# A change to a kernel

A Trainium2 kernel in raw Bass. Each change is traced through the code before it is run; then its result is given, and at the end why.

## The inputs

From the reference program:

~~~python
D_MODEL = 1024
BATCH = 1
SEQ = 512
DEPTH = 1
N_META = 16
EPS = 1e-6
D_FF = 2816
MLA_HEADS = 8
MLA_Q_RANK = 256
MLA_KV_RANK = 128
MLA_NOPE = 64
MLA_ROPE = 32
MLA_V = 64
ROPE_THETA = 10000.0
Q_BLOCK = 128
GDN_HEADS = 8
GDN_DK = 64
GDN_DV = 64
CONV_K = 4
CHUNK = 64
SPLITS = (MLA_Q_RANK, MLA_KV_RANK, MLA_ROPE,
          GDN_HEADS * GDN_DK, GDN_HEADS * GDN_DK, GDN_HEADS * GDN_DV,
          GDN_HEADS, GDN_HEADS, GDN_HEADS * GDN_DV,
          D_MODEL, D_MODEL)
D_IN = sum(SPLITS)
GDN_CONV_CH = 2 * GDN_HEADS * GDN_DK + GDN_HEADS * GDN_DV
HEAD_DIM = 64
D_MIX = D_MODEL
A_HEADS = D_MIX // 2 // HEAD_DIM
A_KV = A_HEADS // 4
B_HEADS = D_MIX // 2 // HEAD_DIM
B_KV = B_HEADS // 4
D_A = A_HEADS * HEAD_DIM
D_B = B_HEADS * HEAD_DIM
KV_A = A_KV * HEAD_DIM
KV_B = B_KV * HEAD_DIM
N_HEADS_TOTAL = A_HEADS + B_HEADS
SWA_WINDOW = 128
ATTN_BLOCK = 128
CMP_LEN = 32
CMP_STRIDE = 16
CMP_HIDDEN = 256
SEL_LEN = 64
SEL_TOPK = 16
NSA_WINDOW = 512
NSA_Q_CHUNK = 32
def setup_inputs(seed=0):
    out = dict(first_inputs(seed))
    for name, value in second_inputs(seed + 1).items():
        if name != "x":
            out[name + "_2"] = value
    return out
def setup_inputs(seed=0):
    import zlib
    import numpy as np
    out = dict(_drawn_inputs(seed))
    spreads = {}
    factors = {'ffn1_norm': 5.821,
     'mix_norm': 4.563,
     'q_norm': 8.0,
     'kv_norm': 8.0,
     'gdn_norm': 7.908,
     'ffn2_norm': 7.483,
     'final_norm': 2.902,
     'b_ada_2': 8.0,
     'norm_gain_2': 5.818,
     'b_nsa_gate_2': 8.0,
     'q_gain_a_2': 8.0,
     'k_gain_a_2': 8.0,
     'sinks_2': 49.783,
     'q_gain_b_2': 8.0,
     'k_gain_cmp_2': 8.0,
     'k_gain_sel_2': 8.0,
     'k_gain_win_2': 8.0,
     'cmp_pos_k_2': 8.0,
     'cmp_pos_v_2': 3.282,
     'w_cmp_k1_2': 5.766,
     'w_cmp_k2_2': 5.322,
     'rel_bias_2': 4.322}
    for name, (base, spread) in spreads.items():
        noise = np.random.default_rng([zlib.crc32(name.encode()), seed]).standard_normal(out[name].shape)
        drawn = base * np.exp(spread * noise) if base else spread * noise
        out[name] = __import__('jax').numpy.asarray(drawn.astype(out[name].dtype))
    for name, factor in factors.items():
        out[name] = (out[name] * factor).astype(out[name].dtype)
    return out
~~~

## The kernel

This version passes the check below. Parts that the changes do not touch are left out, as marked.

~~~python
import math
from contextlib import ExitStack
import numpy as np
import concourse.bass as bass
from concourse import mybir
P = 128
D_MODEL, SEQ, N_META, D_FF = 1024, 512, 16, 2816
EPS = 1e-6
KD = D_MODEL // P
T1 = N_META + SEQ
HT = T1 // 2
NH = 8
FJ = D_FF // P
FH = FJ // 2
QT = SEQ // P
CH = 64
NCH = (T1 + 48) // CH
PAD = NCH * CH - T1
NU = 4 * NCH
# ... lines 20 to 22 left out
LEVELS = 6
# ... lines 24 to 42 left out
for _name, _c in [("ffn1", 8), ("mix", 8), ("ffn2", 8), ("fin", 8), ("ng2", 8), ("qn", 2), ("kvn", 1),
                  ("gdn", 1), ("conv", 48), ("qa", 1), ("qb", 1), ("ka", 1), ("ks", 1), ("kw", 1),
                  ("kc", 1), ("bada", 24), ("dtb", 1), ("alog", 1), ("sink", 8), ("bg", 24),
                  ("posk", 16), ("posv", 16)]:
    COLS[_name] = _n
    _n += _c
NCOLS = _n
TABS = {}
# ... lines 51 to 57 stand in the diff
NTAB = _n
GROUPS = 4 + 3 * QT
def build(nc, io):
    f32, f32r = mybir.dt.float32, mybir.dt.float32r
    ALU, ACT, AX = mybir.AluOpType, mybir.ActivationFunctionType, mybir.AxisListType
# ... lines 63 to 84 left out
    TAB = place("TAB", [P, NTAB])
# ... lines 86 to 107 left out
    RSTD, SQ, _ = region(a_u, ("RSTD", [P, T1], f32), ("SQ", [P, KD, T1], f32))
    _, _, GH, GL, TANH, SILU, GF, ADA, SILUC, JUNK, SILUT, _ = region(
# ... lines 110 to 113 left out
    GHS, GLS, _ = region(a_u + size([P, T1]) + size([P, 48]), ("GHS", [P, FH, SEQ], f32r), ("GLS", [P, FH, SEQ], f32r))
    REV = TAB[0:16, TABS["oh"]:TABS["oh"] + 383]
    NROW = NCH * CH
# ... lines 117 to 119 left out
    RQ, RK, _ = region(a_u + 8 * size([P, T1]) + size([P, 3, T1]), ("RQ", [P, T1], f32), ("RK", [P, T1], f32))
    ROT, a_rot = region(a_u + 4 * size([P, T1]), ("ROT", [P, 4, SEQ], f32))
    KROT = PR
    QH, KH, a_qk = region(arena, ("QH", [96, NH, SEQ], f32), ("KH", [96, NH, T1], f32))
    assert a_qk <= a_u
    VM, PB1, PTS1, PTM, PM, ZERO, DSB1, OTF1, NM1, RS1, RI1, NMF1, a_at1 = region(
# ... lines 126 to 129 left out
    CHM, _ = region(a_qk, ("CHM", [P, 2, P], f32r))
    RW, GPA, a_rw = region(a_at1, ("RW", [P, 3, NROW], f32), ("GPA", [P, 5, NU], f32))
# ... lines 132 to 134 left out
    GSQ, _ = region(a_tr - size([P, 8, T1]), ("GSQ", [P, 8, T1], f32))
    TR, a_prc = region(a_tr, ("TR", [40, 4, NROW], f32))
    EU, _ = region(a_tr, ("EU", U3, f32))
    PRC, GPB, _ = region(a_prc, ("PRC", [P, 12, NROW], f32), ("GPB", [P, NU], f32))
    CT1 = TAB[:, TABS["cos"]:TABS["cos"] + 2 * T1].rearrange("p (a b) -> p a b", a=2)
# ... lines 140 to 145 left out
    VTANH, _ = region(arena + 2 * size(U3), ("VTANH", [P, 4, T1], f32))
# ... lines 147 to 150 left out
    VN, _ = region(a_qk + 3 * size(U3), ("VN", [P, 2, 4, CH], f32))
    UL2, UH2, _ = region(a_prc + 12 * size([P, NROW]) - 2 * size([P, KD, SEQ]), ("UL2", [P, KD, SEQ], f32r),
                         ("UH2", [P, KD, SEQ], f32r))
    GOH, GOL, OSQ, OR, ZT, _ = region(
# ... lines 155 to 164 left out
    XP, _ = region(a_oc - size([P, QT, SEQ]), ("XP", [P, 2, 16, 64], f32))
    HTN, HCT, _ = region(a_oc, ("HTN", [P, 256], f32), ("HCT", [P, 256], f32))
    CPT, _ = region(a_oc, ("CPT", [NCMP, 2, NH, P], f32))
# ... lines 168 to 171 left out
    KSQ, KRS, _ = region(a_psq, ("KSQ", [P, 32], f32), ("KRS", [P, 32], f32))
    PSQ, PRS = (TAB[:, TABS[x]:TABS[x] + 2 * SEQ].rearrange("p (a b) -> p a b", a=2) for x in ("cos", "lvl"))
    CPB, _ = region(a_v, ("CPB", [P, 4 * NH, NCMP], f32))
    YH, YL, _ = region(arena, ("YH", [P, KD, SEQ], f32r), ("YL", [P, KD, SEQ], f32r))
# ... lines 176 to 178 left out
    OB, YF, _ = region(a_v, ("OB", [P, SEQ], f32), ("YF", [P, SEQ], f32))
    DSB = KEEP[:, 0:SEQ]
    PS = ctx.enter_context(nc.psum_tensor("PS", [P, 8, 512], f32))
# ... lines 182 to 184 left out
    def col(name, k=0, n=1):
        return COL[:, COLS[name] + k:COLS[name] + k + n]
    IDENT, ONES, BONES = tab("ident"), tab("ones"), tab("bones")
# ... lines 188 to 231 left out
    uq_ps, q_act, kn_ps, k_act, kr_rdy, rot_rdy, kr_in = (sem(x) for x in (
        "q_tile_in_psum", "q_nope_copied", "k_tile_in_psum", "k_nope_copied", "k_rope_ready", "q_rope_read", "k_rope_products"))
    s_ps, max_rdy, exp_rdy = sem("scores_in_psum"), sem("max_ready"), sem("exp_ready")
# ... lines 235 to 237 left out
    cv_m, cv_c, cv_t, cv_s = sem("conv_taps_added"), sem("conv_done"), sem("conv_tanh"), sem("conv_silu")
    l_sq, l_ss, l_r = sem("qk_conv_squared"), sem("qk_conv_summed"), sem("qk_conv_logs")
    gt_a, gt_d = sem("gate_scalar_steps"), sem("gate_vector_steps")
# ... lines 241 to 243 left out
    gp_ps, gp_ev, gp_x = sem("per_token_in_psum"), sem("per_token_read"), sem("per_token_exp")
# ... lines 245 to 268 left out
    kv_rdy, row_st, kx_ld, qx_ld, px_d = (sem(x) for x in (
        "key_or_value_copied", "gate_rows_stored", "k_rows_spread",
        "q_rows_spread", "exponents_shifted"))
    pc_rdy1, ri_rdy, den_ps, den_rdy, ob_rdy, far_rdy = (sem(x) for x in (
# ... lines 273 to 289 left out
        after = chunk_width(ORDER[at_ + 1], 0) if at_ + 1 < len(ORDER) else 0
# ... lines 291 to 329 left out
    R8, A8, B8 = slice(32, 32 + NH), slice(64, 64 + NH), slice(96, 96 + NH)
# ... lines 331 to 346 left out
    LATENT = [dict(g=g, qi=QT - 1 - g, j=j, w=P * (QT - g), n=N_META + P * (QT - g), last=j == 3)
# ... lines 348 to 358 left out
    def _(sp):
# ... lines 360 to 364 left out
        sp.dma_start(TAB[:, 0:TABS["cos"]], io["tabs"][:, 0:TABS["cos"]]).then_inc(ones_ld, 16)
        def load(name):
            def body(n, j, turn, slot, nxt):
# ... lines 368 to 373 left out
                src = io[name][j] if name != "mg" else io["mg"][j, :, 0:w]
                sp.dma_start(RAW[:, slot, 0:w], src).then_inc(raw_ld[slot], 16)
                if isinstance(n, int) and n == 1:
                    sp.dma_start(RELB[:, :], io["rel"]).then_inc(tab_ld, 16)
                    sp.dma_start(TAB[:, TABS["cos"]:], io["tabs"][:, TABS["cos"]:]).then_inc(tab_ld, 16)
            return body
        def spread_rows():
            sp.wait_ge(gt_d, 6)
            sp.dma_start(io["rows"][0], RW[B8, 0, :]).then_inc(row_st, 16)
            sp.dma_start(io["rows"][1], RW[A8, 1, :]).then_inc(row_st, 16)
# ... lines 384 to 389 left out
                                 bass.AP(io["rows"].tensor, (NH * i + p) * NROW, [[0, CH], [2 * NROW, 4], [1, NROW]]))\
# ... lines 391 to 400 left out
        for j in range(4):
            sp.wait_ge(evac, n0 + j + 1)
            sp.dma_start(io["out"][2 * j:2 * j + 2].rearrange("k p t -> p k t"),
                         H[:, 2 * j:2 * j + 2, N_META:T1]).then_inc(out_st, 16)
        sp.wait_ge(out_st, 64)
    @block.gpsimd
    def _(pool):
# ... lines 408 to 414 left out
                pool.dma_start(ADA[:, s, :], io["ada"][2 * i + s]).then_inc(ada_ld[s], 16)
        pool.wait_ge(rev_rdy, 1)
        pool.wait_ge(mm_done, START["uq"])
        pool.dma_start(io["rev"][:, :, 0:383], REV.unsqueeze(1).to_broadcast([16, P, 383]))\
# ... lines 419 to 435 stand in the diff
        pool.dma_start(W1K[:, :, :], io["w1k"]).then_inc(w1_ld, 16)
        pool.dma_start(W2C[:, :, :, :], io["w2"]).then_inc(w1_ld, 16)
        pool.wait_ge(rev_st, 32)
        pool.wait_ge(hc_ps, 1)
# ... lines 440 to 444 left out
    def _(pe):
        mm = nc.tensor.matmul
        def mm3(out, slot, c, hi, lo, first, last, w=P):
# ... lines 448 to 573 left out
        for b, (a, m) in enumerate(spans(0, T1)):
            for g in range(4):
                for i in range(2):
                    last = mm(PS[32 + 32 * i:40 + 32 * i, 4 + b, 0:m], tab("hs", NH * g, NH * (g + 1)),
# ... lines 578 to 580 left out
        pe.wait_ge(rot_rdy, 1)
# ... lines 582 to 585 left out
        pe.wait_ge(l_r, 2)
        for t in (0, 1):
            up_query(t)
        pe.wait_ge(kv_rdy, 2)
        up_key(2, 2)
# ... lines 591 to 609 stand in the diff
        def qk_products(b):
            for r in range(UB):
                u = b * UB + r
                for p in range(2):
                    rows = slice(CH * p, CH * (p + 1))
                    def bank(i):
                        return PS[rows, 4 * (b % 2) + i, r * CH:(r + 1) * CH]
                    i64 = TAB[rows, TABS["i64"]:TABS["i64"] + CH]
# ... lines 618 to 621 left out
        def latent_attention():
            n = len(LATENT)
            for i in range(n + 3):
                if i < n:
                    x, s = LATENT[i], i % 2
                    if i == WIDE:
                        pe.wait_ge(exp_rdy, 2 * WIDE - 1)
                    elif i > WIDE:
                        pe.wait_ge(exp_rdy, 2 * (i - 1))
                    for p in range(2):
                        h = x["j"] + 4 * p
                        if 0 < i < WIDE:
                            pe.wait_ge(exp_rdy, 2 * (i - 1) + p + 1)
                        q = QH[0:96, h, P * x["qi"]:P * (x["qi"] + 1)]
                        for k0, k1 in ((0, min(x["n"], SEQ)), (SEQ, x["n"])):
                            if k1 > k0:
                                last = mm(scores(i, p, k0, k1), q, KH[0:96, h, k0:k1], start=True, stop=True)
# ... lines 639 to 652 stand in the diff
                    x, s = LATENT[i - 2], i % 2
# ... lines 654 to 660 stand in the diff
                            last = nc.tensor.transpose(PS[:, 4 + p, t * P:(t + 1) * P],
# ... lines 662 to 668 stand in the diff
                                                IDENT)
                if i == n + 1:
                    qk_products(0)
                if 0 <= i - 3 < n:
# ... lines 673 to 680 stand in the diff
                        mm(PS[:, 6, :], ZERO[:, :], ZERO[:, :].unsqueeze(1).to_broadcast([P, 4, P]), start=True,
                           stop=False)
                    for t in range(x["qi"] + 1):
                        for p in range(2):
                            h = x["j"] + 4 * p
# ... lines 686 to 693 left out
                if 0 <= i - 2 < n and LATENT[i - 2]["last"]:
                    g = LATENT[i - 2]["g"]
# ... lines 696 to 702 left out
        def pair_attention():
            n = len(PAIRS)
            for i in range(n + 3):
                if i < n:
                    x, s = PAIRS[i], i % 2
                    if i >= 2:
                        pe.wait_ge(exp_rdy, U0 + 2 * (i - 1))
# ... lines 710 to 720 left out
                if 0 <= i - 2 < n:
                    x, s = PAIRS[i - 2], i % 2
                    for p in range(2):
                        pe.wait_ge(exp_rdy, U0 + 2 * (i - 2) + p + 1)
                        if i >= 3:
                            pe.wait_ge((pt_rdy, pc_rdy1)[p], I0 + i - 2)
# ... lines 727 to 730 left out
                if 0 <= i - 2 < n and PAIRS[i - 2]["last"]:
# ... lines 732 to 735 left out
                    for j in range(4):
                        for p in range(2):
                            f = RI2[:, NH * g + 2 * j + p:NH * g + 2 * j + p + 1].to_broadcast([P, CH])
                            last = mm(PS[CH * p:CH * (p + 1), 7, P * j:P * (j + 1)], f, IDENT, start=True, stop=True)
                    last.then_inc(den_ps, 1)
                if 0 <= i - 3 < n:
                    x, s = PAIRS[i - 3], (i - 3) % 2
                    pe.wait_ge(pt_rdy, I0 + i - 2)
                    pe.wait_ge(pc_rdy1, I0 + i - 2)
# ... lines 745 to 747 left out
                    for t in range(tiles_):
                        for p in range(2):
                            rows = slice(CH * p, CH * (p + 1))
                            v = VT[:, x["first"] + t, P * x["b"] + CH * p:P * x["b"] + CH * (p + 1)]
                            last = mm(PS[rows, 6, P * x["j"]:P * (x["j"] + 1)], v,
# ... lines 753 to 760 stand in the diff
        pe.wait_ge(pt_rdy, len(LATENT))
        pe.wait_ge(pc_rdy1, len(LATENT))
        pe.wait_ge(o_free, QT)
        for b in range(1, NB):
# ... lines 765 to 768 left out
        for b in range(NB):
            if b >= 2:
                pe.wait_ge(vb_rdy, b - 1)
            for r in range(UB):
                u = b * UB + r
                for p in range(2):
                    rows = slice(CH * p, CH * (p + 1))
# ... lines 776 to 779 left out
        for g in range(NB // SIDE):
            for lv in range(LEVELS):
# ... lines 782 to 796 left out
                for x in range(SIDE if lv else 0):
                    b = SIDE * g + x
                    pe.wait_ge(ab_rdy, SIDE * ((LEVELS - 1) * g + lv - 1) + x + 1)
# ... lines 800 to 811 left out
            for x in range(SIDE):
                b = SIDE * g + x
                pe.wait_ge(t_rdy, SIDE * (LEVELS * (g + 1) - 1) + x + 1)
# ... lines 815 to 1025 left out
    def _(act):
        A = nc.scalar.activation
# ... lines 1028 to 1036 left out
        def rstd(out, sums, d, scale=1.0, eps=0):
# ... lines 1038 to 1041 left out
        def row_factors(v):
            c0, w = NORMS[v]
            act.wait_ge(ss_done, TURN[v])
            if v == 0:
                r = RSTD[:, :].rearrange("p (b e n) -> p e b n", b=2, e=2)
                for e in range(2):
                    last = A(r[:, e, :, :], PS[:, e:4:2, e * HT:e * HT + T1 // 4], ACT.Ln, bias=CST[:, 0:1],
                             scale=1.0 / D_MODEL)
                chain(last)
                A(RSTD[:, :], RSTD[:, :], ACT.Exp, scale=-0.5).then_inc(rstd_rdy, 1)
# ... lines 1052 to 1057 left out
        def ffn(f, c0, w):
            for half in range(2):
                m0 = f * FJ + half * FH - START[f"f{f + 1}u{half}"]
                def up(n, j, turn, slot, nxt):
# ... lines 1062 to 1069 left out
                    A(TANH[:, slot, 0:w], SILU[:, slot, 0:w], ACT.Tanh, scale=0.5).then_inc(tanh_rdy, 1)
                    act.wait_ge(gf_rdy, q + 1)
                    A(hidden(f)[0][:, j, 0:w], GF[:, slot, 0:w], ACT.Copy).then_inc(gh_rdy, 1)
# ... lines 1073 to 1090 left out
        A(first_half(WHI, 0), first_half(RAW, 0), ACT.Copy).then_inc(hi_rdy, 1)
# ... lines 1092 to 1094 left out
        A(first_half(WHI, 1), first_half(RAW, 1), ACT.Copy).then_inc(hi_rdy, 1)
# ... lines 1096 to 1102 left out
        A(SILUT[:, :], SILUC[:, :], ACT.Tanh, scale=0.5).then_inc(ct_rdy, 1)
        ready_for_rstd()
        ffn(0, 0, T1)
        def conv_tanh(c):
            for t in (2 * c - 4, 2 * c - 3):
                act.wait_ge(cv_c, t + 1)
                if t >= 2:
                    act.wait_ge(cv_s, t - 1)
                A(CTT[:, t % 2, :], CT[:, t % 2, :], ACT.Tanh, scale=0.5).then_inc(cv_t, 1)
        def conv_squares(c):
            t = 2 * c - 4
            act.wait_ge(cv_s, t + 2)
            A(GSQ[:, t:t + 2, :], PRC[:, t:t + 2, PAD:], ACT.Square).then_inc(l_sq, 2)
        def latents(j):
# ... lines 1117 to 1120 left out
            if j == 4:
                act.wait_ge(gt_d, 1)
                A(TR[R8, 2:4, :], TR[R8, 2:4, :], ACT.Exp).then_inc(gt_a, 1)
                A(CST[R8, 2:3], COL[R8, COLS["alog"]:COLS["alog"] + 1], ACT.Exp).then_inc(gt_a, 1)
                act.wait_ge(gt_a, 2)
                A(TR[R8, 2:4, :], TR[R8, 2:4, :], ACT.Ln, bias=1.0).then_inc(gt_a, 1)
# ... lines 1127 to 1130 left out
            if j == 5:
                act.wait_ge(c_f, 1)
                A(CHI[:, :, :], CF[:, :, :], ACT.Copy).then_inc(c_hi, 1)
# ... lines 1134 to 1146 left out
        for h in range(NH):
            A(KH[CH:96, h, :], KROT[CH:96, 0, :], ACT.Copy).then_inc(kr_rdy, 1)
        conv_squares(5)
        scale = -float(96) ** -0.5
        def copy_query(i, t):
            act.wait_ge(uq_ps, 4 + i + 1)
            for p in range(2):
                A(QH[0:CH, 2 * t + p, :], PS[CH * p:CH * (p + 1), 4 + t, 0:SEQ], ACT.Copy,
                  scale=scale).then_inc(q_act, 1)
        def copy_key(i, t, b):
            act.wait_ge(kn_ps, i)
            for p in range(2):
                A(halves(KH[0:CH, 2 * t + p, :]), PS[CH * p:CH * (p + 1), b:b + 2, 0:HT], ACT.Copy).then_inc(k_act, 1)
        copy_query(0, 2)
        copy_query(1, 3)
        chain(A(CST[:, 3:4], EPS_AP, ACT.Ln))
        act.wait_ge(gt_d, 4)
        act.wait_ge(l_ss, 1)
        for i, rows in enumerate((R8, A8)):
# ... lines 1166 to 1172 stand in the diff
        def latent_attention():
            n = len(LATENT)
            for i in range(n + 4):
                if 0 <= i - 2 < n:
                    w, s = LATENT[i - 2]["w"], i % 2
                    act.wait_ge(pt_ps, 2 * (i - 2) + 1)
                    if i >= 4:
                        act.wait_ge(pv_done, i - 3)
                    last = A(PTS1[:, s, 0, 0:w], PS[:, 4, 0:w], ACT.Copy)
                    act.wait_ge(pt_ps, 2 * (i - 2) + 2)
                    if LATENT[i - 2]["last"]:
                        last = A(PTM[:, :], PS[:, 7, 0:P], ACT.Copy)
                    last.then_inc(pt_rdy, 1)
                if i < n:
                    x, s = LATENT[i], i % 2
                    for p in range(2):
                        c = 2 * i + p
                        act.wait_ge(max_rdy, c + 1)
                        A(PB1[:, s, p, 0:x["n"]], scores(i, p, 0, x["n"]), ACT.Exp, bias=NM1[:, c:c + 1],
                          scale=-1.0, accum_out=RS1[:, c:c + 1]).then_inc(exp_rdy, 1)
                if 0 <= i - 2 < n and LATENT[i - 2]["last"]:
                    g = LATENT[i - 2]["g"]
                    act.wait_ge(den_ps, g + 1)
# ... lines 1196 to 1211 stand in the diff
                    qi = LATENT[i - 4]["qi"]
                    act.wait_ge(ot_f, LATENT[i - 4]["g"] + 1)
                    A(OTH[:, 0:4, P * qi:P * (qi + 1)], OTF1[:, :].rearrange("p (f q) -> p f q", f=4),
                      ACT.Copy).then_inc(ot_hi, 1)
        def pair_attention():
            n = len(PAIRS)
            ys = 0
            for i in range(n + 5):
                if 0 <= i - 2 < n:
# ... lines 1221 to 1224 left out
                    A(PTS2[:, i % 2, 0, 0:w], PS[:, 4, 0:w], ACT.Copy).then_inc(pt_rdy, 1)
                if 0 <= i - 2 < n and PAIRS[i - 2]["last"]:
# ... lines 1227 to 1230 left out
                    A(DSB, PS[:, 7, :], ACT.Copy).then_inc(den_rdy, 1)
                if i < n:
                    x, s = PAIRS[i], i % 2
                    for p in range(2):
# ... lines 1235 to 1238 left out
                        A(PB2[:, s, p, 0:x["w"]], PS[:, 2 - 2 * s + p, 0:x["w"]], ACT.Exp, bias=NM2[:, c:c + 1],
                          scale=-1.0, accum_out=RS2[:, c:c + 1]).then_inc(exp_rdy, 1)
# ... lines 1241 to 1243 left out
                if 0 <= i - 4 < n and PAIRS[i - 4]["last"] and PAIRS[i - 4]["kind"] != "sel":
# ... lines 1245 to 1248 left out
                    A(YH[:, f:f + 4, P * x["qi"]:P * (x["qi"] + 1)],
                      YF[:, :].rearrange("p (f q) -> p f q", f=4), ACT.Copy).then_inc(ot_hi, 1)
        latent_attention()
        act.wait_ge(cv_c, 12)
        A(VTANH[:, :, :], PRC[:, 8:12, PAD:], ACT.Tanh, scale=0.5).then_inc(cv_t, 4)
# ... lines 1254 to 1256 left out
        for g in range(NB // SIDE):
            for lv in range(1, LEVELS):
                for x in range(SIDE):
                    act.wait_ge(a_ps, SIDE * (LEVELS * g + lv) + x + 1)
                    if lv > 1 or g:
                        act.wait_ge(d_ps, SIDE * ((LEVELS - 1) * g + lv - 2) + x + 1)
                    A(AB[:, x, :, :], PS[:, 2 * x, 0:UB * CH].rearrange("p (r c) -> p r c", c=CH),
                      ACT.Copy).then_inc(ab_rdy, 1)
# ... lines 1265 to 1269 left out
            for x in range(SIDE):
                b = SIDE * g + x
                act.wait_ge(uw_ps, b + 1)
                A(units(KBG, b), PS[:, 2 * x + 1, 0:UB * CH].rearrange("p (r c) -> p r c", c=CH),
                  ACT.Copy).then_inc(w_rdy, 1)
        for n in range(NCH):
            act.wait_ge(o_ps, n + 1)
            A(chunk_of(TTT, n), PS[:, 2 + n % 2, 0:4 * CH].rearrange("p (t c) -> p t c", c=CH),
              ACT.Copy).then_inc(o_ev, 1)
        act.wait_ge(o_ev, NCH)
        A(OSQ[:, :, :], pair_rows(TTT)[:, :, PAD + N_META:], ACT.Square).then_inc(osq_rdy, 1)
        def z_tanh(c):
            act.wait_ge(evac, START["z"] + c + 1)
            A(OSQ[:, 2 * c:2 * c + 2, :], ZT[:, 2 * c:2 * c + 2, :], ACT.Tanh, scale=0.5).then_inc(zt_rdy, 1)
        def delta_high(c):
            act.wait_ge(gof_rdy, c + 1)
            A(GOH[:, 2 * c:2 * c + 2, :], OR[:, 2 * c:2 * c + 2, :], ACT.Copy).then_inc(goh_rdy, 1)
# ... lines 1287 to 1291 left out
        A(OR[:, :, :], OR[:, :, :], ACT.Exp, scale=-0.5).then_inc(or_rdy, 1)
# ... lines 1293 to 1295 left out
        def merge(n, j, turn, slot, nxt):
# ... lines 1297 to 1300 left out
            if slot == 1:
                act.wait_ge(evac, n)
                A(TG[:, :, :], TG[:, :, :], ACT.Tanh, scale=0.5).then_inc(tg_rdy, 1)
                act.wait_ge(mf_rdy, d1)
                k = d1 - 1
                A(MH[:, k, :], MF[:, 1, :], ACT.Copy).then_inc(mh_rdy, 1)
# ... lines 1307 to 1318 left out
        for k in range(KD):
            act.wait_ge(uf_rdy, k + 1)
            A(UHS[:, k, :], SQ[:, k, N_META:T1], ACT.Identity, bias=MOD[:, k:k + 1]).then_inc(uh_rdy, 1)
# ... lines 1322 to 1408 left out
    def _(dve):
        V = nc.vector
        chain = Chain(dve, dve_chain)
        TT, STT, TS = V.tensor_tensor, V.scalar_tensor_tensor, V.tensor_scalar
# ... lines 1413 to 1449 left out
        def ffn(f, c0, w):
            gh, gl = hidden(f)
            for half in range(2):
# ... lines 1453 to 1499 left out
                if f == 0 and half == 0:
                    dve.wait_ge(rev_ps, 1)
                    TS(REV, PS[0:16, 6, 0:383], -1.0, None, ALU.mult).then_inc(rev_rdy, 1)
# ... lines 1503 to 1552 left out
        def conv_tap(t, d, y):
            x, w, e = PRC[:, t, PAD:], col("conv", 4 * t + d), 3 - d
            if d == 3:
                if t >= 2:
                    dve.wait_ge(cv_s, t - 1)
                TS(y, x, w, None, ALU.mult).then_inc(cv_m, 1)
            else:
                dve.wait_ge(cv_m, 3 * (t - t % 2) + 2 * e + t % 2 - 1)
                STT(y[:, e:T1], x[:, 0:T1 - e], w, y[:, e:T1], ALU.mult, ALU.add)\
                    .then_inc(cv_m if d else cv_c, 1)
# ... lines 1563 to 1566 left out
                    conv_tap(t, d, CT[:, t % 2, :])
        def value_taps(i):
            for t0, i0 in ((8, 6), (10, 10)):
                if i0 <= i < i0 + 4:
                    d = i - i0
# ... lines 1572 to 1582 stand in the diff
            for t in (2 * c - 4, 2 * c - 3):
                dve.wait_ge(cv_t, t + 1)
                dve.wait_ge(cv_c, t + 1)
                STT(PRC[:, t, PAD:], CTT[:, t % 2, :], 1.0, CT[:, t % 2, :], ALU.add, ALU.mult)\
                    .then_inc(cv_s, 1)
        def gate_inputs():
            dve.wait_ge(evac, START["w1"] + 2)
            V.memset(TR[R8, 0:2, 0:PAD], 0.0).then_inc(dve_chain, 1)
            TS(TR[R8, 0, PAD:], PR[R8, 3, :], COL[R8, COLS["dtb"]:COLS["dtb"] + 1], None, ALU.add)\
                .then_inc(dve_chain, 1)
            chain.n += 2
            chain(TS(TR[R8, 1, PAD:], PR[0:NH, 3, :], -1.0, None, ALU.mult))
            chain(TS(TR[R8, 2:4, :], TR[R8, 0:2, :], -1.0, None, ALU.mult))
            TT(TR[R8, 2:4, :], TR[R8, 0:2, :], TR[R8, 2:4, :], ALU.min).then_inc(gt_d, 1)
        def gate_logs():
            dve.wait_ge(gt_a, 3)
            chain(STT(TR[R8, 0:2, :], TR[R8, 0:2, :], 0.0, TR[R8, 2:4, :], ALU.max, ALU.add))
            V.memset(TR[R8, 2, 0:PAD], 0.0).then_inc(dve_chain, 1)
            V.memset(TR[R8, 3, :], 1.0).then_inc(dve_chain, 1)
            chain.n += 2
            TS(TR[R8, 2, PAD:], TR[R8, 0, PAD:], CST[R8, 2:3], -1.0, ALU.mult, ALU.mult).then_inc(gt_d, 1)
            dve.wait_ge(dve_chain, chain.n)
            V.memset(TR[R8, 3, :].rearrange("p (n c) -> p n c", c=CH)[:, :, 0:1], 0.0).then_inc(gt_d, 1)
        def gate_sums():
            V.tensor_tensor_scan(RW[R8, 2, :], TR[R8, 3, :], TR[R8, 2, :], 0.0, ALU.mult, ALU.add)\
                .then_inc(gt_d, 1)
            V.tensor_copy(RW[A8, 0, :], TR[R8, 1, :]).then_inc(dve_chain, 1)
            chain.n += 1
        def gate_exponents():
            dve.wait_ge(gt_d, 5)
            dve.wait_ge(l_r, 2)
            STT(RW[A8, 1, :], RW[R8, 0, :], -0.5, RW[R8, 2, :], ALU.mult, ALU.add).then_inc(dve_chain, 1)
            TT(TR[R8, 2, :], RW[R8, 2, :], TR[R8, 1, :], ALU.subtract).then_inc(dve_chain, 1)
            chain.n += 2
            dve.wait_ge(dve_chain, chain.n)
            chain(STT(RW[B8, 0, :], RW[R8, 1, :], -0.5, TR[R8, 2, :], ALU.mult, ALU.add))
            STT(RW[R8, 0, :], RW[R8, 1, :], 0.5, RW[R8, 2, :], ALU.mult, ALU.add).then_inc(gt_d, 1)
        def gate_columns():
# ... lines 1621 to 1631 stand in the diff
        def with_conv(n, j, turn, slot, nxt):
            into(n, j, turn, slot, nxt)
            chain.n += 1
            if j == 0:
                V.memset(PRC[:, :, 0:PAD], 0.0)
            if j == 2:
                gate_inputs()
            if j == 7:
                dve.wait_ge(c_lo, 1)
                V.memset(RW[:, 0:2, :], 0.0).then_inc(gt_d, 1)
                dve.wait_ge(gt_d, 4)
# ... lines 1643 to 1672 left out
        scale = -float(96) ** -0.5
        cos, sin = tab("cos", 0, T1), tab("sin", 0, T1)
        dve.wait_ge(cv_s, 8)
        dve.wait_ge(uq_ps, 4)
        for r in range(2):
            STT(ROT[:, r, :], PS[:, r, 0:SEQ], scale, cos[:, N_META:T1], ALU.mult, ALU.mult)
# ... lines 1679 to 1689 stand in the diff
                    .then_inc(kv_rdy, 1)
        gate_exponents()
        dve.wait_ge(q_act, NH)
        dve.sem_inc(evac, 1)
        dve.wait_ge(kr_rdy, NH)
        for i, c in enumerate((CHI, CLO)):
            last = V.tensor_copy(CHM[:, i, :].rearrange("k (r m) -> k r m", r=NH),
                                 c[:, 2, 0:N_META].bitcast(f32).unsqueeze(1).to_broadcast([P, NH, N_META]))
        last.then_inc(kv_rdy, 1)
        def value_tile(t):
            if t:
                dve.wait_ge(kn_ps, 4 + t)
                V.tensor_copy(VM[:, t, :], PS[:, 3 + t, 0:SEQ]).then_inc(kv_rdy, 1)
            else:
                dve.wait_ge(kn_ps, 9)
                TT(VM[:, 0, :].rearrange("r (j p d) -> r p j d", j=4, p=2),
                   PS[:, 4, 0:SEQ].rearrange("r (p j d) -> r p j d", p=2, j=4),
                   tab("hm", 0, NH).rearrange("r (p j) -> r p j", p=2).unsqueeze(3).to_broadcast([P, 2, 4, CH]),
                   ALU.mult).then_inc(kv_rdy, 1)
        def latent_attention():
            n = len(LATENT)
            value_tile(1)
            for i in range(n + 6):
# ... lines 1713 to 1729 left out
                        V.tensor_reduce(NMF1[:, 2 * i:2 * i + 2], PS[:, 2 * s:2 * s + 2, 0:w - P], AX.X, ALU.min)\
                            .then_inc(far_rdy, 1)
                        for p in range(2):
                            minima(p)
# ... lines 1734 to 1743 stand in the diff
                    dve.wait_ge(exp_rdy, 2 * i)
                    V.reciprocal(RI1[:, NH * g:NH * (g + 1)], sums).then_inc(ri_rdy, 1)
                if i == 1:
# ... lines 1747 to 1754 stand in the diff
                    dve.wait_ge(pt_ps, 2 * (i - 2) + 2)
                    if i >= 4:
                        dve.wait_ge(pv_done, i - 3)
                    V.tensor_copy(PTS1[:, i % 2, 1, 0:w], PS[:, 5, 0:w]).then_inc(pc_rdy1, 1)
                value_taps(i)
                if 0 <= i - 5 < n and LATENT[i - 5]["last"]:
                    qi = LATENT[i - 5]["qi"]
                    sl = slice(P * qi, P * (qi + 1))
                    dve.wait_ge(ot_hi, LATENT[i - 5]["g"] + 1)
                    TT(OTL[:, 0:4, sl], OTF1[:, :].rearrange("p (f q) -> p f q", f=4),
                       OTH[:, 0:4, sl].bitcast(f32), ALU.subtract).then_inc(ot_lo, 1)
                if 0 <= i - 3 < n and LATENT[i - 3]["last"]:
                    g = LATENT[i - 3]["g"]
# ... lines 1768 to 1772 left out
        def pair_attention():
# ... lines 1774 to 1777 left out
            for i in range(n + 6):
                if i < n:
# ... lines 1780 to 1795 left out
                    if x["last"] and x["kind"] == "A":
# ... lines 1797 to 1800 left out
                        TT(SNK[:, 0:8].rearrange("p (j a) -> p j a", a=2),
                           NM2[:, NH * g:NH * (g + 1)].rearrange("p (j a) -> p j a", a=2),
                           col("sink", 0, 8).rearrange("p (a j) -> p j a", a=2), ALU.add).then_inc(sink_s, 1)
                if i < 2:
                    gate_silu(9 + i)
                if 0 <= i - 1 < n and PAIRS[i - 1]["last"]:
# ... lines 1807 to 1809 left out
                    dve.wait_ge(exp_rdy, U0 + 2 * i)
# ... lines 1811 to 1819 left out
                if 0 <= i - 2 < n:
# ... lines 1821 to 1824 left out
                    V.tensor_copy(PTS2[:, i % 2, 1, 0:w], PS[:, 5, 0:w]).then_inc(pc_rdy1, 1)
# ... lines 1826 to 1874 left out
        for b in range(NB):
            dve.wait_ge(vt_ps, b + 1)
            TT(units(VB, b), PS[:, 3 + 4 * (b % 2), 0:UB * CH].rearrange("p (r c) -> p r c", c=CH),
               along(GPA[:, 1, b * UB:(b + 1) * UB], UB), ALU.mult).then_inc(vb_rdy, 1)
# ... lines 1879 to 2168 left out
def tables():
    t = np.zeros((P, NTAB), np.float32)
    def put(name, a):
        t[:a.shape[0], TABS[name]:TABS[name] + a.shape[1]] = a
# ... lines 2173 to 2178 left out
    ang = (pos[:, None] * inv[None, :]).astype(np.float32)
    put("cos", np.cos(ang).T[p % 16])
    put("sin", np.sin(ang).T[p % 16] * np.where(p % 32 < 16, -1, 1)[:, None])
    k = np.arange(256)
    dist = P + p[:, None] - k[None]
    put("mA", np.where((dist >= 0) & (dist < P), 0, -NEG))
    put("mB", np.where(dist >= 0, 0, -NEG))
    n = np.arange(NCMP)
    ok = np.stack([(16 * n[None] + 31) <= (P * q + p[:, None]) for q in range(QT)], 1).reshape(P, -1)
    put("cneg", np.where(ok, 0, NEG))
    put("c01", ok.astype(np.float32))
    s, c = (p % CH)[:, None], np.arange(CH)[None]
    put("i64", (s == c).astype(np.float32))
    put("mlater", np.where(c >= s, 0, NEG))
    hs = np.zeros((P, 4, NH), np.float32)
# ... lines 2194 to 2200 stand in the diff
    for h in range(NH):
        sel[h, P * (h // 2) + CH * (h % 2):P * (h // 2) + CH * (h % 2 + 1)] = 1
    sel[32:40] = sel[64:72] = sel[0:8]
    put("sel", sel)
    d = 255 - np.arange(383)
    nn = np.maximum(d, 0)
    nf = np.maximum(nn, 1).astype(np.float32)
    large = 16 + (np.log(nf / np.float32(16)) / np.float32(np.log(8.0)) * np.float32(16)).astype(np.int32)
    bucket = np.where(nn < 16, nn, np.minimum(large, 31))
    put("oh", (np.arange(32)[:, None] == bucket[None]).astype(np.float32))
# ... lines 2211 to 2219 left out
def lay_out(x):
# ... lines 2221 to 2269 left out
    def put(name, v):
        c[:, COLS[name]:COLS[name] + v.shape[1]] = v
# ... lines 2272 to 2275 left out
    for name, key in (("gdn", "gdn_norm"), ("qa", "q_gain_a_2"), ("qb", "q_gain_b_2"), ("ka", "k_gain_a_2"),
                      ("ks", "k_gain_sel_2"), ("kw", "k_gain_win_2"), ("kc", "k_gain_cmp_2")):
        put(name, np.tile(x[key][0], 2)[:, None])
# ... lines 2279 to 2286 left out
def program(nc, shapes):
    io = {n: nc.dram_tensor("in_" + n, s, mybir.dt.float32, kind="ExternalInput").ap()
          for n, s in shapes.items()}
    io["rev"] = nc.dram_tensor("rev", [16, P, 384], mybir.dt.float32).ap()
    io["rows"] = nc.dram_tensor("rows", [2, NH, NCH * CH], mybir.dt.float32).ap()
    io["rev0"] = nc.dram_tensor("rev0", [16], mybir.dt.float32).ap()
    io["out"] = nc.dram_tensor("out", [KD, P, SEQ], mybir.dt.float32, kind="ExternalOutput").ap()
# ... lines 2294 to 2303 left out
~~~

## The check

Each version is built for the chip and then run in the instruction-level simulator with its race detector on. The run must end, and the outputs must be finite and agree with the reference within bounds. A version can fail by a data race, a semaphore race, a deadlock, NaN or inf, wrong values, a read of memory that it has not written, or a refusal by the build. The simulator fills memory that was never written with NaN and refuses most reads of bytes that still belong to an earlier tile. The race detector takes semaphore waits and drains, with what follows from them, as order. Queue order serves between TensorE's matmuls and transposes, except in the row-tile case below; on another engine it does not order a compute instruction's write after an earlier compute instruction's read, whatever the distance. It also counts as data races, when nothing orders them, two engines on one PSUM bank and 32-partition quadrant, reads included; two matmuls from different row tiles of one tiling mode into one bank and quadrant; and two Pool instructions in which different Q7 cores both read or both write the same 16 partitions, the cores being counted from each operand's start partition. A wait on an engine's compute instruction covers its earlier compute instructions. Most reads of SBUF or PSUM bytes last written under another tensor's name are refused, padding included.

## Change 1, to the kernel above

~~~diff
--- before.py
+++ after.py
@@ -51,7 +51,7 @@
 _n = 0
 for _name, _c in [("ident", 128), ("ones", 128), ("bones", 128), ("cos", T1), ("sin", T1),
                   ("mA", 256), ("mB", 256), ("cneg", 4 * NCMP), ("c01", 4 * NCMP), ("i64", CH),
-                  ("mlater", CH), ("hs", 4 * NH), ("hm", NH), ("lvl", LEVELS * CH), ("sel", 4 * 128),
+                  ("mlater", CH), ("hs", 4 * NH), ("hm", 64), ("lvl", LEVELS * CH), ("sel", 4 * 128),
                   ("oh", 383)]:
     TABS[_name] = _n
     _n += _c
@@ -419,17 +419,21 @@
             .then_inc(rev_st, 16)
         pool.dma_start(io["rev0"].unsqueeze(1), REV[:, 0:1]).then_inc(rev_st, 16)
         G2, G1 = nc.gpsimd.tensor_tensor, nc.gpsimd.tensor_scalar
-        pool.wait_ge(gp_ev, 1)
+        pool.wait_ge(rot_rdy, 1)
+        for h in (1, 5, 2, 6):
+            rows = slice(32 * (h % 4), 32 * (h % 4) + 32)
+            G2(QH[CH:96, h, :], ROT[rows, h // 4, :], ROT[rows, 2 + h // 4, :], ALU.add).then_inc(px_d, 1)
+        pool.wait_ge(gt_d, 8)
         pool.wait_ge(kx_ld, 32)
         G2(EU[:, :, :], EU[:, :, :], along(GPA[:, 0, :], NU), ALU.subtract).then_inc(px_d, 1)
-        pool.wait_ge(px_d, 1)
+        pool.wait_ge(px_d, 5)
         G1(EU[:, :, :], EU[:, :, :], 16.0, None, ALU.min).then_inc(px_d, 1)
         pool.wait_ge(qx_ld, 32)
         pool.wait_ge(kn_ps, 9)
         G2(IX[:, :, :], QX[:, :, :], along(GPA[:, 0, :], NU), ALU.subtract).then_inc(px_d, 1)
-        pool.wait_ge(px_d, 3)
+        pool.wait_ge(px_d, 7)
         G1(IX[:, :, :], IX[:, :, :], 16.0, None, ALU.min).then_inc(px_d, 1)
-        pool.wait_ge(px_d, 4)
+        pool.wait_ge(px_d, 8)
         G2(IX[:, :, :], IX[:, :, :], over(tab("mlater", 0, CH), NU), ALU.add).then_inc(px_d, 1)
         pool.wait_ge(ss_done, TURN[5])
         pool.dma_start(W1V[:, :, :], io["w1v"]).then_inc(w1_ld, 16)
@@ -591,19 +595,23 @@
         pe.wait_ge(uq_ps, 8)
         pe.sem_inc(mm_done, 1)
         pe.wait_ge(q_act, 8)
+        pe.wait_ge(kv_rdy, 7)
         for t in (1, 2):
             up_value(t, 3 + t)
-        def per_token():
-            pe.wait_ge(gt_d, 6)
-            for m in range(5):
-                w = min(P, NROW - P * m)
-                mm(PS[0:w, 6, 24 * m:24 * m + 24].rearrange("c (i h) -> c i h", i=3), RW[:, 0, P * m:P * m + w],
-                   IDENT[:, 32:P].rearrange("p (i c) -> p i c", i=3)[:, :, 0:NH], start=True, stop=True)
-            for t in range(4):
-                last = mm(PS[:, 6, P + NCH * t:P + NCH * (t + 1)],
-                          TAB[R8, TABS["sel"] + t * P:TABS["sel"] + (t + 1) * P],
-                          RW[R8, 2, CH - 1:NROW:CH], start=True, stop=True)
-            last.then_inc(gp_ps, 1)
+        def per_token(part):
+            if part == 0:
+                pe.wait_ge(gt_d, 6)
+                pe.wait_ge(kv_rdy, 11)
+                for m in range(5):
+                    w = min(P, NROW - P * m)
+                    mm(PS[0:w, 7, 24 * m:24 * m + 24].rearrange("c (i h) -> c i h", i=3), RW[:, 0, P * m:P * m + w],
+                       IDENT[:, 32:P].rearrange("p (i c) -> p i c", i=3)[:, :, 0:NH], start=True, stop=True)
+            else:
+                for t in range(4):
+                    last = mm(PS[:, 7, P + NCH * t:P + NCH * (t + 1)],
+                              TAB[R8, TABS["sel"] + t * P:TABS["sel"] + (t + 1) * P],
+                              RW[R8, 2, CH - 1:NROW:CH], start=True, stop=True)
+                last.then_inc(gp_ps, 1)
         def cvu(group, u, p):
             t, n = divmod(u, NCH)
             return PRC[CH * p:CH * (p + 1), 4 * group + t, n * CH:(n + 1) * CH]
@@ -639,14 +647,14 @@
                         if i < WIDE or p:
                             last.then_inc(s_ps, 1)
                 if i == 0:
-                    pe.wait_ge(k_act, 2)
                     for t in (3, 4):
                         up_value(t, 3 + t)
                 if i == 1:
-                    pe.wait_ge(kv_rdy, 6)
+                    pe.wait_ge(kv_rdy, 8)
                     up_value(0, 4)
-                    pe.wait_ge(kv_rdy, 8)
-                    per_token()
+                if 2 <= i < 4:
+                    per_token(i - 2)
+                if i == 2:
                     pe.wait_ge(kn_ps, 9)
                     pe.sem_inc(mm_done, 1)
                 if 0 <= i - 2 < n:
@@ -654,7 +662,7 @@
                     for p in range(2):
                         pe.wait_ge(exp_rdy, 2 * (i - 2) + p + 1)
                         if i == 2:
-                            pe.wait_ge(kv_rdy, 10)
+                            pe.wait_ge(kv_rdy, 12)
                         else:
                             pe.wait_ge((pt_rdy, pc_rdy1)[p], i - 2)
                         for t in range(x["qi"] + 1):
@@ -662,7 +670,7 @@
                                                        PB1[:, s, p, N_META + t * P:N_META + (t + 1) * P], IDENT)
                         last.then_inc(pt_ps, 1)
                         if p == 0 and x["last"]:
-                            pe.wait_ge(pc_rdy1, i - 2)
+                            pe.wait_ge(gp_ev, 2)
                             if x["g"]:
                                 pe.wait_ge(den_rdy, x["g"])
                             nc.tensor.transpose(PS[:, 7, 0:P], PM[:, x["g"] % 2, :, :].rearrange("q h m -> q (h m)"),
@@ -673,8 +681,6 @@
                     x, s = LATENT[i - 3], (i - 3) % 2
                     pe.wait_ge(pt_rdy, i - 2)
                     pe.wait_ge(pc_rdy1, i - 2)
-                    if i == 3:
-                        pe.wait_ge(gp_ev, 2)
                     if x["j"] == 0 and x["g"]:
                         pe.wait_ge(o_free, x["g"])
                     if x["j"] == 0:
@@ -753,8 +759,8 @@
                                       PTS2[:, s, p, t * P:(t + 1) * P], start=t == 0, stop=t == tiles_ - 1)
                     last.then_inc(pv_done, 1)
         pe.wait_ge(kr_rdy, NH)
-        pe.wait_ge(k_act, 4)
-        pe.wait_ge(kv_rdy, 4)
+        pe.wait_ge(k_act, 2)
+        pe.wait_ge(px_d, 4)
         latent_attention()
         def un(t, u, p):
             return t[CH * p:CH * (p + 1), u, :]
@@ -1166,7 +1172,6 @@
             A(RW[R8, i, PAD:].rearrange("p (b n) -> p b n", b=2), PS[rows, 4:6, 0:HT], ACT.Ln,
               bias=CST[rows, 4 + i:5 + i], scale=64.0 if i == 0 else 1.0).then_inc(l_r, 1)
         chain(A(CST[:, 3:4], EPS_AP, ACT.Exp))
-        copy_key(3, 3, 6)
         copy_query(2, 0)
         copy_query(3, 1)
         copy_key(4, 2, 2)
@@ -1196,16 +1201,25 @@
                     if g:
                         act.wait_ge(o_free, g)
                     A(DSB1[:, :], PS[:, 7, :], ACT.Copy).then_inc(den_rdy, 1)
+                if 0 <= i < n:
+                    x = LATENT[i]
+                    A(PM[:, x["g"] % 2, x["j"]:NH:4, :], PB1[:, i % 2, :, 0:N_META], ACT.Copy)
+                if i in (6, 10):
+                    t0 = 8 if i == 6 else 10
+                    act.wait_ge(cv_c, t0)
+                    for t in (t0, t0 + 1):
+                        A(CT1[:, t - t0, :], PRC[:, t, PAD - 3:PAD - 3 + T1], ACT.Copy,
+                          scale=col("conv", 4 * t)).then_inc(cv_m, 1)
                 if i == 6:
                     act.wait_ge(gt_d, 8)
                     A(GPB[:, :], GPA[:, 3, :], ACT.Exp).then_inc(gp_x, 1)
                     A(GPA[:, 1:3, :], GPA[:, 1:3, :], ACT.Exp).then_inc(gp_x, 1)
                     A(GPA[:, 4, :], GPA[:, 4, :], ACT.Exp).then_inc(gp_x, 1)
                 if i == 13:
-                    act.wait_ge(px_d, 2)
+                    act.wait_ge(px_d, 6)
                     A(EU[:, :, :], EU[:, :, :], ACT.Exp).then_inc(eu_a, 1)
                 if i == n + 1:
-                    act.wait_ge(px_d, 5)
+                    act.wait_ge(px_d, 9)
                     for b in range(NB):
                         A(units(IT, b), units(IX, b), ACT.Exp).then_inc(it_a, 1)
                 if 0 <= i - 4 < n and LATENT[i - 4]["last"]:
@@ -1572,11 +1586,7 @@
                     for t in (t0, t0 + 1):
                         y, w = CT1[:, t - t0, :], col("conv", 4 * t + d)
                         x = PRC[:, t, PAD - 3 + d:PAD - 3 + d + T1]
-                        if d == 0:
-                            if t >= 10:
-                                dve.wait_ge(cv_c, t - 1)
-                            TS(y, x, w, None, ALU.mult).then_inc(cv_m, 1)
-                        else:
+                        if d:
                             dve.wait_ge(cv_m, 3 * (t - t % 2) + 2 * d + t % 2 - 1)
                             STT(y if d < 3 else x, x, w, y, ALU.mult, ALU.add).then_inc(cv_m if d < 3 else cv_c, 1)
         def conv_silu(c):
@@ -1621,11 +1631,11 @@
             dve.wait_ge(gp_ps, 1)
             for e in range(2):
                 for p in range(2):
-                    src = PS[CH * e:CH * (e + 1), 6, 0:15 * NH].rearrange("c (m i t p) -> c i m t p", i=3, m=5, p=2)
+                    src = PS[CH * e:CH * (e + 1), 7, 0:15 * NH].rearrange("c (m i t p) -> c i m t p", i=3, m=5, p=2)
                     last = V.tensor_copy(GPA[CH * p:CH * (p + 1), 0:3, :].rearrange("c i (t n) -> c i n t", t=4)[
                         :, :, e:NCH:2, :], src[:, :, 0:5 - e, :, p])
             last.then_inc(gp_ev, 1)
-            V.tensor_copy(GPA[:, 3, :], PS[:, 6, P:P + NU]).then_inc(gp_ev, 1)
+            V.tensor_copy(GPA[:, 3, :], PS[:, 7, P:P + NU]).then_inc(gp_ev, 1)
             dve.wait_ge(gp_ev, 2)
             TS(GPA[:, 1, :], GPA[:, 1, :], -1.0, -math.log(2.0), ALU.mult, ALU.add).then_inc(gt_d, 1)
             TT(GPA[:, 4, :], GPA[:, 3, :], GPA[:, 0, :], ALU.subtract).then_inc(gt_d, 1)
@@ -1679,11 +1689,11 @@
             last = STT(ROT[:, 2 + r, :], PS[:, 2 + r, 0:SEQ], scale, sin[:, N_META:T1], ALU.mult, ALU.mult)
         last.then_inc(rot_rdy, 1)
         dve.wait_ge(rot_rdy, 1)
-        for h in range(NH):
+        for h in (0, 4, 3, 7):
             rows = slice(32 * (h % 4), 32 * (h % 4) + 32)
             last = TT(QH[CH:96, h, :], ROT[rows, h // 4, :], ROT[rows, 2 + h // 4, :], ALU.add)
         chain(last)
-        for i, t in enumerate((1, 0)):
+        for i, t in enumerate((1, 0, 3)):
             dve.wait_ge(kn_ps, i + 1)
             for p in range(2):
                 V.tensor_copy(halves(KH[0:CH, 2 * t + p, :]), PS[CH * p:CH * (p + 1), 2 * t:2 * t + 2, 0:HT])\
@@ -1734,10 +1744,6 @@
                 if i == 0:
                     value_tile(2)
                     value_tile(3)
-                if 0 <= i - 1 < n:
-                    x = LATENT[i - 1]
-                    dve.wait_ge(exp_rdy, 2 * i)
-                    V.tensor_copy(PM[:, x["g"] % 2, x["j"]:NH:4, :], PB1[:, (i - 1) % 2, :, 0:N_META])
                 if 0 <= i - 1 < n and LATENT[i - 1]["last"]:
                     g = LATENT[i - 1]["g"]
                     sums = RS1[:, NH * g:NH * (g + 1)]
@@ -1747,8 +1753,9 @@
                     value_tile(4)
                     value_tile(0)
                     TS(ZERO[:, :], IDENT, 0.0, None, ALU.mult)
-                    dve.wait_ge(kv_rdy, 10)
+                    dve.wait_ge(kv_rdy, 12)
                     dve.sem_inc(evac, 1)
+                if i == 3:
                     gate_columns()
                 if 0 <= i - 2 < n:
                     w = LATENT[i - 2]["w"]
@@ -2194,7 +2201,7 @@
     for i in range(4):
         hs[0:CH, i, 2 * i] = hs[CH:P, i, 2 * i + 1] = 1
     put("hs", hs.reshape(P, 4 * NH))
-    put("hm", (p[:, None] // N_META == np.arange(NH)[None]).astype(np.float32))
+    put("hm", (p[:, None] // N_META == np.arange(64)[None]).astype(np.float32))
     put("lvl", np.concatenate([((s // (2 << l) == c // (2 << l)) & (s // (1 << l) % 2 == 0)
                                 & (c // (1 << l) % 2 == 1)).astype(np.float32) for l in range(LEVELS)], 1))
     sel = np.zeros((72, 4 * P), np.float32)
~~~

### Trace

1. Diff in order.
- `hm` grows from 8 to 64 columns; `tables()` follows. TAB grows 224 bytes per partition.
- Pool: four QH rope adds (h 1, 5, 2, 6), each incrementing `px_d`. Later `px_d` counts rise by 4, and the `gp_ev` wait becomes `gt_d` 8.
- PE: wait `kv_rdy` 7 before `up_value`. `per_token` is split in two and moves from PSUM bank 6 to bank 7.
- PE latent loop: `kv_rdy` counts rise by 2, the parts run at i=2 and 3, the PM transpose waits `gp_ev` 2, and `i == 3`'s `gp_ev` wait goes.
- PE entry waits: `k_act` 2, `px_d` 4.
- ACT: `copy_key(3, 3, 6)` goes. PM copies and the first value taps (CT1) arrive, and `px_d` waits rise to 6 and 9.
- DVE: the d=0 taps go, `gate_columns` reads bank 7 at i=3, QH heads are 0, 4, 3, 7, key tile 3 is added, and the PM copy goes.

2. Table. `value_tile(0)` reads `tab("hm", 0, NH)`, whose first 8 columns keep their values. Later tables move through TABS, and `PRS` takes 1024 columns from `lvl`, where 384+512+383=1279 remain. The space total cannot be formed from the printed lines; growth is 224 bytes.

3. Pool rope adds. Both inputs of each add share the `rows` slice, and the output starts at partition 64. For h=1 and 5 core 0 reads 32-47; for h=2 and 6 it reads 64-79. Core 0 writes 64-79 each time, so the four do not clash. Does EU, starting at partition 0, clash with them (core 4 on 64-79)? EU waits `gt_d` 8, which comes after `gate_columns`, after `gp_ps`, after PE passed `pe.wait_ge(px_d, 4)`. That chain orders them. ROT is complete at `rot_rdy` 1. PE reads QH after `px_d` 4, so those heads are covered; DVE's heads precede its `kv_rdy` increments.

4. Pool counts. Adds 1-4, EU subtract 5, min 6, IX subtract 7, min 8, add 9. The waits 5, 7, 8 and ACT's 6 and 9 match.

5. `kv_rdy`. Keys (1, 0, 3) with two increments each give 6, CHM gives 7, values 1, 2, 3, 4, 0 give 8, 9, 10, 11, 12. Before the change: 4, 5, then 6 to 10. PE's 7 before `up_value` also covers the DVE reads of banks 6 and 7 by key tile 3, so `up_value(3, 6)` and `up_value(4, 7)` at i=0 are safe without `k_act`. `up_value(0, 4)` at i=1 waits 8, when `value_tile(1)` has read bank 4. `k_act` now totals 2 from `copy_key(4, 2, 2)`, matching the wait.

6. Bank 7. `per_token(0)` at i=2 waits `kv_rdy` 11, when `value_tile(4)` has read the bank. `per_token(1)` at i=3 increments `gp_ps`; DVE reads at its i=3. The first PM transpose is at PE i=5 and waits `gp_ev` 2. Is there a cycle at i=3? PE issues `per_token(1)` before its i=3 transposes and needs `pt_rdy` 1 and `pc_rdy1` 1, both from iteration 2 of ACT and DVE. There is none.

7. ACT's PM copy. At i=0 the queue issues
`A(PB1[:, s, p, 0:x["n"]], scores(...), ACT.Exp, ...).then_inc(exp_rdy, 1)` for p=0 and p=1, then, as `LATENT[i - 2]` and i=6 conditions do not hold,
`A(PM[:, x["g"] % 2, x["j"]:NH:4, :], PB1[:, i % 2, :, 0:N_META], ACT.Copy)`.
The copy reads columns 0:16 of both p of PB1 slot 0, which the two Exps just wrote. The removed DVE block carried `dve.wait_ge(exp_rdy, 2 * i)`, that is 2 for item 0. Does any wait stand in its place? After the p=1 Exp's increment nothing lies between. The p=1 `max_rdy` wait precedes that Exp and speaks of DVE minima.

8. Does ACT's queue order close it? The Trainium skill's Vector page says that same-engine read-after-write without a semaphore is not made safe by the pipeline flush, gives a ScalarE stale-operand case, and says the vendor's compiler puts a semaphore there. The check takes waits and drains as order, with queue order serving between TensorE's matmuls and transposes, except in the row-tile case. The kernel itself writes such waits on ACT: `act.wait_ge(gt_a, 2)` before the Ln on TR, `chain(last)` before RSTD's Exp, `act.wait_ge(o_ev, NCH)` before the OSQ square. The read of PB1 by the copy is therefore unordered after the Exp's write. It recurs on every item without an intervening wait: items 0 and 1, a middle one such as 7, and the last, 15. This is a data race on every schedule.

9. The other ends of that copy. PE's PM transpose at i=5 waits `pt_rdy` 3, from ACT iteration 4, after item 3's copy at iteration 3. Overwriting PB1 slot 0 at ACT i=2 follows scores that waited on `exp_rdy` of item 1, later than copy 0. Both close.

10. First taps on ACT. CT1's count starts at 24, so ACT's two increments for t=8 and 9 give 25 and 26. DVE's d=1 waits are 24+2-1=25 for t=8 and 26 for t=9. Could 26 be met otherwise? DVE's own t=8 STT increments `cv_m` after 25, so ACT's t=8 plus that STT also make 26 while ACT's t=9 is pending. DVE reaches i=7 through `s_ps` and `pt_ps` 12; those rest on ACT's Exps and `pt_rdy` 5, which ACT issues before the i=6 taps. No printed wait orders ACT's t=9 tap before DVE's STT. A semaphore race is possible, but it lies at i=6 and 7, well after step 7's fault at i=0. The wait `cv_c` 8 and 10 before ACT's taps does cover the previous use of CT1.

11. Weighing: the PB1 read-after-write on ACT is certain on every schedule and comes at the first latent item. The `cv_m` ambiguity is second. The PSUM, Pool and count changes close. The forecast is a data race on PB1 between ACT's Exp and its unguarded PM copy.

Verdict before the run: it fails with a data race (chance of passing: 8 in 100).

### Result

The version failed with a data race.

~~~text
RaceCondition: Single-core race (core 0)
READ(PB1_94) without proper synchronization with prior op WRITE(PB1_94) which is Activation instruction #173, but this READ is only synchronized with Activation instructions through #172.
Prior Instruction I-9773 : ACT Activation wait:S[max_ready]>=1 out=[dt.float32@PB1_94_set:[[2112, 128], [1, 528]], dt.float32@RS1_102_set:[[32, 128], [1, 1]]] in=[dt.float32@PS_set:[[4096, 128], [1, 528]], dt.float32@NM1_101_set:[[32, 128], [1, 1]], -1, 0] func=ActivationFunctionType.Exp  update:S[exp_ready]++1
Current Instruction I-9776 : ACT Activation out=[dt.float32@PM_97_set:[[256, 128], [64, 2], [1, 16]]] in=[dt.float32@PB1_94_set:[[2112, 128], [528, 2], [1, 16]], 0, 1, 0] func=ActivationFunctionType.Copy 
~~~

## Trying a fix

Steps 7 and 8 found it: I-9776, the `PM` copy, reads `PB1_94` that I-9773 (#173) wrote, synchronized only through #172. The copy needs `exp_rdy` at 2 * i + 2. Step 10's `cv_m` ambiguity is mended too: both ACT taps must be counted before the first STT.

~~~diff
--- before.py
+++ after.py
@@ -1204,4 +1204,5 @@
                 if 0 <= i < n:
                     x = LATENT[i]
+                    act.wait_ge(exp_rdy, 2 * i + 2)
                     A(PM[:, x["g"] % 2, x["j"]:NH:4, :], PB1[:, i % 2, :, 0:N_META], ACT.Copy)
                 if i in (6, 10):
@@ -1588,5 +1589,5 @@
                         x = PRC[:, t, PAD - 3 + d:PAD - 3 + d + T1]
                         if d:
-                            dve.wait_ge(cv_m, 3 * (t - t % 2) + 2 * d + t % 2 - 1)
+                            dve.wait_ge(cv_m, 3 * (t - t % 2) + max(2, 2 * d + t % 2 - 1))
                             STT(y if d < 3 else x, x, w, y, ALU.mult, ALU.add).then_inc(cv_m if d < 3 else cv_c, 1)
         def conv_silu(c):
~~~

The new wait covers both Exps of the item, and the next item's wait covers this copy before its `PB1` slot is rewritten. For t = 8 the first `cv_m` wait becomes 26, for t = 10 it becomes 32; later counts stay. ACT's taps at i=6 and 10 need nothing from DVE's i=7 and 11, so no cycle appears. The remaining risk is a fault in left-out lines, such as a region shared with `PM` or `CT1`. Chance of passing: 80 in 100.

The patched version passed the check.

The run confirms both waits together; the `cv_m` hunk was not tested alone, and the patched version was not run on a chip. The patch cures the fault and keeps the copy and the first taps on ACT. It gives up issuing the copy, and ACT's later work, before the item's p=1 Exp has completed, and DVE's t=8 and t=10 STTs at d=1 now also wait for ACT's second tap. The printed lines show no other place to mend.

## Why change 1 failed

The deciding rule is in the check's text: waits and drains count as order, and queue order serves between TensorE's matmuls and transposes, except in the row-tile case, so ACT's queue does not order a read after its own write. Before the change the copy stood on DVE behind `dve.wait_ge(exp_rdy, 2 * i)`; that wait left with the block.

Harm on a chip is unclear. The Trainium skill measures stale same-engine reads for a ScalarE accumulator used as the next op's `scale` and for the tail of a tile on VectorE. Both cases differ from this copy, which reads the first 16 columns of each row that the two Exps wrote.

The trace in hindsight. The forecast was right, and steps 7 and 8 decided it.

One false statement, in step 10: "The wait `cv_c` 8 and 10 before ACT's taps does cover the previous use of CT1". That holds for 10. `cv_c` 8 is reached before DVE passes `dve.wait_ge(cv_s, 8)`, so it precedes the rope reads of `cos` and `sin` in those bytes; ACT's later `max_rdy` waits cover those.

Step 10's `cv_m` ambiguity was never shown by a run: the failing run stopped before it. The patched version removes it. For t=8 and 9 at d=1 both waits are 24+2=26, so DVE's t=8 increment cannot stand in for ACT's t=9.

Step 9's "exp_rdy of item 1" rests on `WIDE`, left out. In the patched version the copy's own `exp_rdy` wait at item 1 closes that rewrite whatever `WIDE` is.

To carry over. When a copy moves onto the engine that produces its input, check that the wait the old engine held on the producer's semaphore moves with it, or that another wait or a drain stands in its place; ACT queue order does not replace it under this detector.
